# A change to a kernel

A Trainium2 kernel in raw Bass. Each change is traced through the code before it is run; then its result is given, and at the end why.

## The inputs

From the reference program:

~~~python
D_MODEL = 1024
BATCH = 1
SEQ = 1024
DEPTH = 1
N_META = 16
GLA_WIDTH = D_MODEL // 2
GLA_HEADS = 4
GLA_DV = GLA_WIDTH // GLA_HEADS
GLA_DK = GLA_DV // 2
GLA_QK = GLA_HEADS * GLA_DK
GATE_RANK = 16
GATE_NORM = 16.0
CHUNK = 64
SUB = 16
CONV_CH = D_MODEL - GLA_WIDTH
CONV_K = 3
D_FF = 4 * D_MODEL
EPS = 1e-6
PROJ_SIZES = (GLA_QK, GLA_QK, GLA_WIDTH, GLA_WIDTH, GATE_RANK, CONV_CH, CONV_CH, CONV_CH)
PROJ_WIDTH = 2 * GLA_QK + 2 * GLA_WIDTH + GATE_RANK + 3 * CONV_CH
_first_inputs = first_inputs
_narrow_inputs = first_inputs
HEAD_DIM = 64
W_FOX = (D_MODEL * 3 // 8) // HEAD_DIM * HEAD_DIM
N_HEADS_FOX = W_FOX // HEAD_DIM
CONV_CH_2 = D_MODEL // 4
W_DIL = D_MODEL - W_FOX - CONV_CH_2
N_HEADS_DIL = W_DIL // HEAD_DIM
DILATION_PAIRS = ((128, 1), (512, 4), (2048, 16))
CONV_K_2 = 31
FFN_CONV_K = 3
D_FF_2 = ((8 * D_MODEL // 3 + 127) // 128) * 128
Q_BLOCK = 128
OFF_QA = 0
OFF_KA = OFF_QA + W_FOX
OFF_VA = OFF_KA + W_FOX
OFF_FA = OFF_VA + W_FOX
def setup_inputs(seed=0):
    out = dict(first_inputs(seed))
    for name, value in second_inputs(seed + 1).items():
        if name != "x":
            out[name + "_2"] = value
    for name, value in third_inputs(seed + 2).items():
        if name != "x":
            out[name + "_3"] = value
    return out
def setup_inputs(seed=0):
    import zlib
    import numpy as np
    out = dict(_drawn_inputs(seed))
    spreads = {}
    factors = {'norm1_pre_3': 3.638, 'norm1_post_3': 3.91, 'b_pool_3': 3.636}
    for name, (base, spread) in spreads.items():
        noise = np.random.default_rng([zlib.crc32(name.encode()), seed]).standard_normal(out[name].shape)
        drawn = base * np.exp(spread * noise) if base else spread * noise
        out[name] = jnp.asarray(drawn.astype(out[name].dtype))
    for name, factor in factors.items():
        out[name] = (out[name] * factor).astype(out[name].dtype)
    return out
~~~

## The kernel

This version passes the check below. Parts that the changes do not touch are left out, as marked.

~~~python
from contextlib import ExitStack
import numpy as np
import concourse.bass as bass
from concourse import mybir
F = mybir.dt.float32
R = mybir.dt.float32r
BF = mybir.dt.bfloat16
U8 = mybir.dt.uint8
ALU = mybir.AluOpType
ACT = mybir.ActivationFunctionType
AX = mybir.AxisListType
MUL, ADD, SUB, MAX, MIN = ALU.mult, ALU.add, ALU.subtract, ALU.max, ALU.min
P = 128
S = 1024
NMETA = 16
# ... lines 16 to 22 stand in the diff
assert len(EARLY) + len(ROW_AT) == 44
LEVELS = (64, 32, 16, 8, 4, 2, 1)
# ... lines 25 to 28 left out
    at = 0
# ... lines 30 to 39 left out
    def __init__(self, sem, step=1):
        self.sem, self.step, self.n, self.at = sem, step, 0, {}
    def inc(self, *names):
        self.n += self.step
        for name in names:
            assert self.at.get(name, self.n) == self.n, name
            self.at[name] = self.n
        return self.sem, self.step
    def __call__(self, name):
        return self.sem, self.at[name]
    def now(self):
        return self.sem, self.n
# ... lines 52 to 54 left out
    def wait_ge(self, sem, value):
        if value > self.passed.get(sem.name, 0):
            self.passed[sem.name] = value
            self.e.wait_ge(sem, value)
# ... lines 59 to 69 left out
def half(hf):
    return slice(512 * hf, 512 * hf + 512)
def blk(c):
    return slice(P * c, P * c + P)
def stream(d):
    wl = [("gr", d["w_gr"], True)]
    def plan(name, ap, split=True):
        wl.append((name, ap, split))
    def mlp(up, dn, name_up, name_dn, sizes, pairs=False, aux=(), aux_at=()):
# ... lines 79 to 103 left out
    for m in range(4):
        plan(f"cc{m}", d["w_in"][16 + m])
        plan(f"cx{m}", d["w_in"][20 + m])
# ... lines 107 to 113 stand in the diff
    plan("fa", d["w_fa"])
    for n, m in (("vb", 15), ("qb", 9), ("kb", 12), ("va", 6), ("qa", 0), ("ka", 3)):
# ... lines 116 to 122 left out
    mlp("w_up2", "w_down2", "fup", "fdn", [2] + [4] * 5, pairs=True,
        aux=[(f"b{f}", d["w_in3"][f] if f < 12 else d["w_fc1"][f - 12]) for f in range(4, 44)], aux_at=ROW_AT)
# ... lines 125 to 147 left out
def sub(ap, li):
    w, lo = (2 * LEVELS[li], LEVELS[li]) if li < 7 else (2, li - 7)
# ... lines 150 to 182 left out
def build(nc, d, out):
    ctx = ExitStack()
    with ctx:
# ... lines 186 to 188 left out
        XO, HO = base, base + 32768
        GO = HO + 65536
        WO = GO + 65536
        RO = WO + 24576
        TO = RO + 4096
        CO = TO + 12288
        def at(name, off, shape, dt=F):
            return nc.alloc_sbuf_tensor_at(name, list(shape), dt, offset=off)
# ... lines 197 to 203 left out
        def unit(name, region, n, shape, dt=F):
            return at(name, region + 4096 * n, shape, dt)
        X = at("X", XO, [P, 8, S])
        HH, HL = at("HH", HO, [P, 8, S], R), at("HL", HO + 32768, [P, 8, S], R)
        GH, GL = at("GH", GO, [P, 8, S], R), at("GL", GO + 32768, [P, 8, S], R)
# ... lines 209 to 211 left out
        RT = at("RT", RO, [P, S])
        T = [at(f"T{i}", TO + 4096 * i, [P, S]) for i in range(3)]
        ps = [ctx.enter_context(nc.psum_tensor(f"ps{i}", [P, 1024], F)) for i in range(3)]
        misc = ctx.enter_context(nc.psum_tensor("ps3", [P, 1024], F))
# ... lines 216 to 220 left out
        gprod = const("gprod", [P, 16])
# ... lines 222 to 239 left out
        def col(name, i=0, n=1):
            a, m = COLS[name]
            return cols[:, a + i:a + i + n]
# ... lines 243 to 272 left out
        FM, SRD = at("FM", HO + 15 * 4096 + 3456, [P, 2, 4, 2]), at("SRD", HO + 15 * 4096 + 3520, [P, 8])
        SRF = at("SRF", HO + 15 * 4096 + 3552, [P, 8])
# ... lines 275 to 300 left out
        so = GO + 12 * 4096
# ... lines 302 to 304 left out
        BST = at("BST", so + 10752, [P, 8, 6])
        MV = at("MV", so + 10752 + 192, [P, 8, 2])
# ... lines 307 to 312 stand in the diff
        vsc = nc.dram_tensor("vsc", (S, 384), F, kind="Internal").ap()
        msc = nc.dram_tensor("msc", (S, 36), F, kind="Internal").ap()
# ... lines 315 to 321 stand in the diff
        WX = at("WX", GO + 4 * 4096, [P, 1024], R)
        def whi_of(name):
# ... lines 324 to 329 left out
        def wlo_of(name):
            n = int(np.prod(wl[widx[name]][1].shape[1:]))
            return wlo[widx[name] % 4][:, 0:n]
# ... lines 333 to 338 stand in the diff
        def mlp_plan(up, dn, sizes):
            todo = [("up", 0, j) for j in range(sizes[0])]
            for g in range(len(sizes)):
                if g + 1 < len(sizes):
                    todo += [("up", g + 1, j) for j in range(sizes[g + 1])]
                todo += [("dn", g, m) for m in range(8)]
            return todo
        slot = {}
        names = ("pe_done", "act_done", "dve_done", "pool_done")
# ... lines 348 to 354 stand in the diff
        ZB = [(T[1], T[2], None)] + [(T[0], T[1], T[2])] * 3
# ... lines 356 to 384 left out
        def either(name):
            return po(name) if name in po.at else dv(name)
# ... lines 387 to 405 left out
        def tensor(e):
# ... lines 407 to 411 left out
            one, two = rms[:, 8:16], rms[:, 32:40]
            lent = []
            def lend(g):
                lent.append(turn[0] % 3)
                slot[g] = lent[0]
            def returned(g):
                held[lent.pop()] = g
            def take(g):
                if turn[0] % 3 in lent:
                    turn[0] += 1
                n = turn[0] % 3
                turn[0] += 1
                if held[n]:
                    q.wait_ge(*freed(held[n]))
                held[n], slot[g] = g, n
                return ps[n]
            def weights(name, nk, m=P):
                return (whi_of(name).rearrange("p (k m) -> p k m", k=nk), wlo_of(name).rearrange("p (k m) -> p k m", k=nk))
            def begin(name, hi, lo, toks, nk, k0=0, m=P, ks=None, between=None):
# ... lines 431 to 436 left out
                def step(n):
# ... lines 438 to 448 left out
                    first, last = k == ks[0], k == ks[-1]
# ... lines 450 to 459 left out
            def job(name, hi, lo, toks, nk, **more):
                step = begin(name, hi, lo, toks, nk, **more)
                for n in range(nk):
                    step(n)
            def halves(names, hi, lo, toks, nk, k0=0, between=None, along=False):
                parts = []
                for hf in range(2):
                    order = [(n, k) for k in range(nk) for n in range(len(names))] if along else [(n, k) for n in range(len(names)) for k in range(nk)]
                    for n, k in order:
                        if n == len(parts):
                            parts.append((take(names[n]),) + weights(names[n], nk))
                            q.wait_ge(*po("lo " + names[n]))
# ... lines 472 to 474 left out
                        for tok in toks(k0 + k, hf):
                            q.wait_ge(*tok)
                        e.matmul(o_[:, half(hf)], whi_[:, k, :], hi[k0 + k][:, half(hf)], start=k == 0, stop=False)
                        e.matmul(o_[:, half(hf)], whi_[:, k, :], lo[k0 + k][:, half(hf)], start=False, stop=False)
# ... lines 479 to 484 stand in the diff
                for b in range(4):
                    i = e.matmul(misc[:, at_ + b:at_ + b + 1], T[2][:, blk(4 * hf + b)], ones[:, 0:1], start=(b == 0), stop=True, skip_group_check=True)
                i.then_inc(*pe.inc(f"{n} ss{hf}"))
            def spread_half(n, hf, o_, *tok):
# ... lines 489 to 492 left out
                i.then_inc(*pe.inc(f"{n} sp{hf}"))
# ... lines 494 to 524 left out
            def sums(n, last, lastb=None):
                q.wait_ge(*last)
                for b in range(8):
                    i = e.matmul(misc[:, 512 + b:513 + b], T[2][:, blk(b)], ones[:, 0:1], start=(b == 0), stop=True, skip_group_check=True)
                i.then_inc(*pe.inc(n + " ss"))
                if lastb:
                    q.wait_ge(*lastb)
                    for b in range(8):
                        i = e.matmul(misc[:, 520 + b:521 + b], T[1][:, blk(b)], ones[:, 0:1], start=False, stop=True, skip_group_check=True)
                    i.then_inc(*pe.inc(n + " ssb"))
# ... lines 535 to 540 left out
            def spread_misc(g, r, *tok):
                for t in tok:
                    q.wait_ge(*t)
                for b in range(8):
                    i = e.transpose(misc[:, blk(b)], r[:, b:b + 1].broadcast_to([P, P]), ident[:])
                i.then_inc(*pe.inc(g))
# ... lines 547 to 553 left out
            hhs, hls = [HH[:, k, :] for k in range(8)], [HL[:, k, :] for k in range(8)]
# ... lines 555 to 658 left out
            rows = []
            def row(f):
                e.matmul(misc[:, f:f + 1], adat[:, f % 2, :], ones[:, 0:1], start=True, stop=True).then_inc(*pe.inc(f"row{f}"))
            def row_step(n):
                for f in rows:
                    if f == 0:
                        q.wait_ge(*ac("n2 rt"))
# ... lines 666 to 673 stand in the diff
                        spread_misc(norm + " sp", one, dv(norm + " r1"))
                n = 0
                for what, g, j in mlp_plan(up, dn, sizes):
# ... lines 677 to 684 left out
                    elif norm or g < len(sizes) - 1 or j < 6:
# ... lines 686 to 690 left out
                        else:
                            halves([f"{dn}{g}_5", f"{dn}{g}_6", f"{dn}{g}_7"], ghs, gls, lambda k, hf: [po(f"{up}lo{4 * g + k - s_}")], sizes[g], k0=s_, between=tail)
# ... lines 693 to 699 stand in the diff
            job("gg0", hhs, hls, h3, 8)
            q.wait_ge(*dv("mod"))
# ... lines 702 to 1016 left out
            for n_, (t_, tok) in enumerate(((T[2], dv("nf acc5 h1")), (T[1], ac("nf sq6 h1")), (T[0], ac("nf sq7 h1")))):
                q.wait_ge(*tok)
# ... lines 1019 to 1022 left out
        def scalar(e):
# ... lines 1024 to 1027 left out
            def highs(upto):
                while todo and widx[todo[0]] <= upto:
                    name = todo.pop(0)
                    q.wait_ge(*dma[f"w{widx[name] % 4}"](name))
                    if name == "fa1_1":
# ... lines 1033 to 1038 stand in the diff
                        q.wait_ge(*pe(ring[ridx[name] - 2]))
                    e.activation(whi_of(name), raw_of(name), ACT.Copy).then_inc(*ac.inc("hi " + name))
            def behind(name):
                highs(widx[name] + 2)
            def square(n, k, x, *tok):
                for t in tok:
                    q.wait_ge(*t)
                if k == 0:
                    e.activation(T[2][:], x, ACT.Square).then_inc(*ac.inc(f"{n} sq0"))
                else:
                    if k > 2:
                        q.wait_ge(*either(f"{n} acc{k - 2}"))
                    e.activation(T[(k - 1) % 2][:], x, ACT.Square).then_inc(*ac.inc(f"{n} sq{k}"))
# ... lines 1052 to 1055 left out
            def root(n, width, double=False):
                q.wait_ge(*pe(n + (" ssb" if double else " ss")))
                e.activation(rms[:, 0:8], misc[:, 512:520], ACT.Sqrt, scale=1.0 / width, bias=epsc[:]).then_inc(*ac.inc(n + " sd"))
                if double:
                    q.wait_ge(*dv(n + " s2"))
                    e.activation(rms[:, 16:24], rms[:, 16:24], ACT.Sqrt, scale=1.0 / width, bias=epsc[:]).then_inc(*ac.inc(n + " sd2"))
            def to_rt(n, *tok):
                for t in tok:
                    q.wait_ge(*t)
                q.wait_ge(*pe(n + " sp"))
                e.activation(RT[:], misc[:], ACT.Copy).then_inc(*ac.inc(n + " rt"))
# ... lines 1067 to 1073 left out
            def meta_out(name, dst, *tok):
# ... lines 1075 to 1077 left out
                e.activation(dst, misc[0:dst.shape[0], 512:512 + dst.shape[1]], ACT.Copy).then_inc(*ac.inc(name + " meta"))
            def logsig(n, zs, bias, o_abs, *tok):
# ... lines 1080 to 1083 left out
                e.activation(o_abs, o_abs, ACT.Exp, scale=-1.0).then_inc(*ac.inc(n + " exp"))
                q.wait_ge(*ac.now())
                e.activation(o_abs, o_abs, ACT.Ln, bias=onec[0:o_abs.shape[0], :]).then_inc(*ac.inc(n + " ln"))
            def turned(g, dst):
                q.wait_ge(*pe(g))
                return e.activation(dst, v3(ps[slot[g]][:], 8), ACT.Copy)
            def high(n, x, dst, *tok, scale=1.0):
# ... lines 1091 to 1096 stand in the diff
            q.wait_ge(*dma["meta"]("meta"))
            highs(1)
            for n in range(2):
                e.activation(SQM[:, :, n, :], XM[:], ACT.Square).then_inc(*ac.inc("sqm" if n else "sqm0"))
            q.wait_ge(*pe("meta ss"))
            e.activation(st[0:2 * NMETA, 0:1], misc[0:2 * NMETA, 0:1], ACT.Sqrt, scale=1.0 / 1024, bias=epsc[0:2 * NMETA, :]).then_inc(*ac.inc("meta sd"))
# ... lines 1103 to 1132 left out
            def fills(name, only=None):
                for x in FILL.get(name, ()):
# ... lines 1135 to 1149 left out
                    elif x[0] == "front":
                        o_ = ps[slot[f"o{a}"]]
                        s4 = st[:, 4 * (a % 2):4 * (a % 2) + 4]
# ... lines 1153 to 1180 left out
            for m in range(4):
# ... lines 1182 to 1192 left out
                e.activation(T[(8 + m) % 3][:], U[:, 2:], ACT.Copy, scale=col("conv1", 3 * m + 2)).then_inc(*ac.inc(f"c1 {m}"))
# ... lines 1194 to 1198 left out
            high("yh7", T[(8 + 3) % 3][:], Yhi[7], dv("yc3"), pe("o7"))
            e.activation(SC[:], col("c", 0, 8), ACT.Silu).then_inc(*ac.inc("sc"))
# ... lines 1201 to 1210 stand in the diff
                    q.wait_ge(*dv(f"{up}t{f}"))
                    if bias:
# ... lines 1213 to 1215 left out
                    if f >= 8:
                        q.wait_ge(*pe(f"{dn}{f // 4 - 2}_7"))
# ... lines 1218 to 1220 left out
                    e.activation(GH[:, sl, :], t[:], ACT.Copy).then_inc(*ac.inc(f"{up}hi{f}"))
                for what, g, j in mlp_plan(up, dn, sizes):
# ... lines 1223 to 1239 left out
                    else:
# ... lines 1241 to 1243 left out
                        if g == 0 and first_copy:
                            q.wait_ge(*pe(f"{dn}0_{j}"))
                            for t_ in first_copy[1](j):
                                q.wait_ge(*t_)
                            e.activation(X[:, j, :], ps[slot[f"{dn}0_{j}"]][:], ACT.Copy).then_inc(*ac.inc(f"{first_copy[0]} {j}", f"free {dn}0_{j}"))
# ... lines 1249 to 1252 left out
            def after_row(name):
                i = widx[name] + 1
# ... lines 1255 to 1265 stand in the diff
            behind("gv0")
            def gate(m):
# ... lines 1268 to 1271 left out
                e.activation(YC[:, m, :], UC[:, m, 30:], ACT.Identity, scale=col("conv2", 31 * m + 30), bias=col("conv2_b", m)).then_inc(*ac.inc(f"yc{m}"))
# ... lines 1273 to 1584 left out
        def vector(e):
            q = Waits(e)
            def tt(o, a, b, op, *names):
                e.tensor_tensor(o, a, b, op).then_inc(*dv.inc(*names))
            def stt(o, a, s_, b, op0, op1, *names):
                e.scalar_tensor_tensor(out=o, in0=a, scalar=s_, in1=b, op0=op0, op1=op1).then_inc(*dv.inc(*names))
# ... lines 1591 to 1595 left out
            def low(n, x, g, hi, dst):
                q.wait_ge(*ac(n.replace("hl", "hh")))
                e.scalar_tensor_tensor(out=dst, in0=x, scalar=g, in1=hi.bitcast(F), op0=MUL, op1=SUB).then_inc(*dv.inc(n))
            def square_sum(n, k):
                if k == 0:
                    return
                q.wait_ge(*ac(f"{n} sq{k}"))
                if k > 1:
                    q.wait_ge(*either(f"{n} acc{k - 1}"))
                e.tensor_tensor(T[2][:], T[2][:], T[(k - 1) % 2][:], ADD).then_inc(*dv.inc(f"{n} acc{k}"))
# ... lines 1606 to 1705 left out
            def fills(name, only=None):
                for x in FILL.get(name, ()):
# ... lines 1708 to 1738 left out
                    elif x[0] == "front":
                        s4 = st[:, 4 * (a % 2):4 * (a % 2) + 4]
# ... lines 1741 to 1792 left out
            def to_x(name, m, *names):
                q.wait_ge(*pe(name))
                tt(X[:, m, :], ps[slot[name]][:], X[:, m, :], ADD, "free " + name, *names)
# ... lines 1796 to 1817 stand in the diff
                    t = T[f % 3]
                    q.wait_ge(*pe(f"{up}{f}"))
                    if f > 2:
                        q.wait_ge(*po(f"{up}lo{f - 3}"))
# ... lines 1822 to 1829 left out
                for what, g, j in mlp_plan(up, dn, sizes):
# ... lines 1831 to 1833 left out
                    if what == "up":
# ... lines 1835 to 1841 left out
                        elif f == 2 and not norm:
                            q.wait_ge(*ac("nx rt"))
# ... lines 1844 to 1855 left out
                            on_last(j - 1)
                if norm:
# ... lines 1858 to 1867 stand in the diff
            q.wait_ge(*dv.now())
# ... lines 1869 to 1871 left out
            q.wait_ge(*ac("n3 rt"))
# ... lines 1873 to 2297 left out
        def gpsimd(e):
# ... lines 2299 to 2302 left out
            def lows(upto):
                while todo and widx[todo[0]] <= upto:
                    name = todo.pop(0)
                    q.wait_ge(*ac("hi " + name))
                    e.tensor_tensor(wlo_of(name), raw_of(name), whi_of(name).bitcast(F), SUB).then_inc(*po.inc("lo " + name))
            def behind(name):
                lows(widx[name] + 2)
            def tt(o, a, b, op, *names):
                e.tensor_tensor(o, a, b, op).then_inc(*po.inc(*names))
            def square_sum(n, k):
                q.wait_ge(*ac(f"{n} sq{k}"))
                if k > 1:
                    q.wait_ge(*either(f"{n} acc{k - 1}"))
                tt(T[2][:], T[2][:], T[(k - 1) % 2][:], ADD, f"{n} acc{k}")
            def low(n, x, hi, dst, tok):
                q.wait_ge(*tok)
                tt(dst, x, hi.bitcast(F), SUB, n)
# ... lines 2320 to 2339 left out
            for m in range(4):
                for n in ("cc", "cx", "cb"):
                    behind(f"{n}{m}")
                    for x in FILL.get(f"{n}{m}", ()):
                        if x[0] == "back":
                            c = x[1]
                            low(f"yl c{c}a", SGC[:, c % 2, 0:2], GH[:, 0:2, blk(c)], GH[:, 4:6, blk(c)], ac(f"yh c{c}"))
# ... lines 2347 to 2354 stand in the diff
                for t in tok:
                    q.wait_ge(*t)
                tt(w_, w_, vec.unsqueeze(2).broadcast_to([P, 8, P]), MUL, name)
            def mlp(up, dn, sizes, step=None, late=1):
                n = 0
                for what, g, j in mlp_plan(up, dn, sizes):
# ... lines 2361 to 2365 left out
                    if what == "up" and 4 * g + j >= late:
# ... lines 2367 to 2378 stand in the diff
                q.wait_ge(*dma[f"x{k}"]("spill1"))
# ... lines 2380 to 2485 left out
        def sync(e):
            q = Waits(e)
            w_todo = list(range(len(wl)))
            def load(sem_name, o, i, name):
                e.dma_start(o, i).then_inc(*dma[sem_name].inc(name))
            def loads(upto):
                while w_todo and w_todo[0] <= upto:
                    j = w_todo.pop(0)
                    name, ap, sp_ = wl[j]
                    if j >= 4:
                        n0, _, sp0 = wl[j - 4]
# ... lines 2497 to 2501 left out
            def behind(name):
                loads(widx[name] + 4)
# ... lines 2504 to 2558 left out
            q.wait_ge(*dv("c1 3"))
            for k in (6, 7):
# ... lines 2561 to 2577 stand in the diff
            q.wait_ge(*ac("vbT2"))
            load("vs", vsc.rearrange("(b p) c -> p b c", p=P), VB[:], "vs")
# ... lines 2580 to 2652 left out
        (pe, ac, dv, po), dma = counts(Draft)
# ... lines 2654 to 2656 left out
        (pe, ac, dv, po), dma = counts(Count)
# ... lines 2658 to 2696 left out
    a["w_ada"] = tiles(g["w_ada_3"])
# ... lines 2698 to 2782 left out
~~~

## The check

Each version is built for the chip and then run in the instruction-level simulator with its race detector on. The run must end, and the outputs must be finite and agree with the reference within bounds. A version can fail by a data race, a semaphore race, a deadlock, NaN or inf, wrong values, a read of memory that it has not written, or a refusal by the build. The simulator fills memory that was never written with NaN and refuses most reads of bytes that still belong to an earlier tile. The race detector takes semaphore waits and drains, with what follows from them, as order. Queue order serves between TensorE's matmuls and transposes, except in the row-tile case below; on another engine it does not order a compute instruction's write after an earlier compute instruction's read, whatever the distance. It also counts as data races, when nothing orders them, two engines on one PSUM bank and 32-partition quadrant, reads included; two matmuls from different row tiles of one tiling mode into one bank and quadrant; and two Pool instructions in which different Q7 cores both read or both write the same 16 partitions, the cores being counted from each operand's start partition. A wait on an engine's compute instruction covers its earlier compute instructions. Most reads of SBUF or PSUM bytes last written under another tensor's name are refused, padding included.

## Change 1, to the kernel above

~~~diff
--- before.py
+++ after.py
@@ -16,7 +16,8 @@
 EPS = 1e-6
 FF2 = 2816
 NPAIR = FF2 // 128
-ADA_AT = sorted([n for n in range(4, 88) if (n - 4) % 12 in (0, 1, 2, 5, 7, 9)] + [15, 27, 39, 51, 63, 75])
+ADAS = [[3 * (n // 2) + i for i in ((0, 1) if n % 2 == 0 else (2,))] for n in range(32)]
+PARTS = ("p1", "p5", "p6", "p2", "p7", "p4", "p3")
 EARLY = ("qa1", "qa2", "ka0", "ka1")
 ROW_AT = [n for n in range(2, 62) if n < 5 or 14 <= n < 53 and (n - 14) % 12 < 3
           or n >= 18 and (n - 18) % 12 in range(1, 7) or n == 61]
@@ -107,7 +108,13 @@
         plan(f"cb{m}", d["w_in"][12 + m])
     for m in range(8):
         plan(f"wo{m}", d["w_out"][m])
-    mlp("w_up", "w_down", "up", "dn", [4] * 8, aux=[(f"ada{m}", d["w_ada"][m]) for m in range(48)], aux_at=ADA_AT)
+    for m in range(32):
+        plan(f"up{m}", d["w_up"][m])
+    for n in range(32):
+        g, m = divmod(n, 8)
+        plan(f"dn{g}_{m}", d["w_down"][m, :, 1024 * g:1024 * g + 1024])
+        for f in ADAS[n]:
+            plan(f"ada{f}", d["w_ada"][f], split=False)
     w = d["w_in2"]
     for n, m in (("gg0", 20), ("gv0", 18), ("gg1", 21), ("gv1", 19)):
         plan(n, w[m])
@@ -307,6 +314,16 @@
         RV = at("RV", so + 10752 + 256, [P, 8])
         PBI = at("PBI", so + 10752 + 288, [P, 4])
         XR = unit("XR", HO, 0, [P, 8, S])
+        OAT = {"p1": HO + 32768, "p5": HO + 49152, "p6": HO, "p4": HO + 16384, "p2": GO, "p7": GO + 16384, "p3": GO + 32768}
+        OH = {p: at(f"OH{p}", OAT[p], [P, 4, 512], R) for p in PARTS}
+        OL = {p: at(f"OL{p}", OAT[p] + 8192, [P, 4, 512], R) for p in PARTS}
+        OF = {p: at(f"OF{p}", OAT[p] + 8192, [P, 4, 512]) for p in PARTS}
+        so = GO + 12 * 4096
+        SF = {p: [at(f"SF{p}{i}", so + 2048 * (2 * j + i), [P, 512]) for i in range(2)] for j, p in enumerate(("p5", "p6", "p3"))}
+        SL = {p: [at(f"SL{p}{i}", so + 2048 * (2 * j + i), [P, 512], R) for i in range(2)] for j, p in enumerate(("p5", "p6", "p3"))}
+        TX = unit("TX", GO, 15, [P, S])
+        HF, GF = unit("HF", HO, 8, [P, 8, S]), unit("GF", GO, 8, [P, 8, S])
+        hsc = nc.dram_tensor("hsc", (32, P, S), F, kind="Internal").ap()
         ysc = nc.dram_tensor("ysc", (P, 8, S), F, kind="Internal").ap()
         sgsc = nc.dram_tensor("sgsc", (P, 4, S), F, kind="Internal").ap()
         xsc = nc.dram_tensor("xsc", (P, 8, S), F, kind="Internal").ap()
@@ -315,7 +332,7 @@
         csc = nc.dram_tensor("csc", (6, S), F, kind="Internal").ap()
         wl = stream(d)
         widx = {name: i for i, (name, ap, sp_) in enumerate(wl)}
-        cut = [name for name, ap, sp_ in wl if sp_]
+        cut = [name for name, ap, sp_ in wl if sp_ and not (name[:2] == "up")]
         cidx = {name: i for i, name in enumerate(cut)}
         ring = [name for name in cut if name != "fa1_1"]
         ridx = {name: i for i, name in enumerate(ring)}
@@ -333,6 +350,22 @@
         def raw_of(name):
             n = int(np.prod(wl[widx[name]][1].shape[1:]))
             return raw[widx[name] % 4][:, 0:n]
+        wb = ridx["wo6"] % 2
+        WH = [at(f"WH{i}", WO + 16384 + 4096 * ((wb + i // 2) % 2) + 2048 * (i % 2), [P, 512], R) for i in range(4)]
+        def pair_of(t, n):
+            return (f"{t}{2 * n}", f"{t}{2 * n + 1}")
+        def part(t, n, p):
+            a, b = pair_of(t, n)
+            if p in SF:
+                return SF[p][n % 2][:], SL[p][n % 2][:]
+            name, h = {"p1": (a, 0), "p2": (a, 1), "p7": (b, 0), "p4": (b, 1)}[p]
+            return raw_of(name)[:, half(h)], wlo_of(name)[:, half(h)]
+        def corners(t, n):
+            xz, yw = ps[slot[t + " xz"]], ps[slot[t + " yw"]]
+            return xz[:, half(0)], xz[:, half(1)], yw[:, half(0)], yw[:, half(1)]
+        TB = [TX, T[1], T[0], T[2]]
+        def hidden(n):
+            return TB[2 * (n % 2)], TB[2 * (n % 2) + 1]
         metas = ["gr", "k0", "k1"] + [f"v{m}" for m in range(4)] + [f"{n}{m}" for m in range(4) for n in ("cc", "cx")]
         def mt_of(name):
             return MT[name not in ("gr", "k0", "k1")][:, 0:16 if name == "gr" else P]
@@ -348,7 +381,7 @@
         dnames = (["const", "meta", "mask", "wg", "sgl0", "sgl1", "vs", "cs", "cn0", "cn1", "cn2", "v4", "v16", "b3", "out"]
                   + [f"x{k}" for k in range(8)] + [f"w{k}" for k in range(4)] + [f"sg{k}" for k in range(4)]
                   + [f"yc{k}" for k in range(4)] + [f"yl{k}" for k in range(4)] + ["ml", "mn"]
-                  + [f"xr{k}" for k in range(8)])
+                  + [f"xr{k}" for k in range(8)] + [f"h{k}" for k in range(4)] + [f"hr{k}" for k in range(16)])
         sems = {n: sem(n) for n in names} | {n: sem("d_" + n) for n in dnames}
         def counts(kind):
             return [kind(sems[n]) for n in names], {n: kind(sems[n], 16) for n in dnames}
@@ -479,6 +512,32 @@
                         i = e.matmul(o_[:, half(hf)], wlo_[:, k, :], hi[k0 + k][:, half(hf)], start=False, stop=k == nk - 1)
                         if k == nk - 1:
                             i.then_inc(*pe.inc(names[n] if hf else names[n] + " h0"))
+            def fast(t, n, ready=None, between=None):
+                bx, bz, by, bw = corners(t, n)
+                bank = {"p1": bx, "p2": bx, "p5": bz, "p3": bz, "p6": by, "p7": by, "p4": bw}
+                for j, p in enumerate(PARTS):
+                    w = 7 * n + j
+                    q.wait_ge(*po(f"{t}lo {n} {p}"))
+                    if p == "p2":
+                        q.wait_ge(*ac(f"{t}s {n}"))
+                    elif p == "p7":
+                        q.wait_ge(*dv(f"{t}u2 {n}"))
+                    elif p == "p3":
+                        q.wait_ge(*dv(f"{t}c22a {n}"))
+                    elif n:
+                        q.wait_ge(*dv({"p1": f"{t}c11 {n - 1}", "p5": f"{t}c12a {n - 1}", "p6": f"{t}u3 {n - 1}", "p4": f"{t}c21a {n - 1}"}[p]))
+                    wh, wl_ = WH[w % 4][:].rearrange("p (k m) -> p k m", k=4), part(t, n, p)[1].rearrange("p (k m) -> p k m", k=4)
+                    for k in range(4):
+                        if between:
+                            between(p, k)
+                        if ready:
+                            for tok in ready(p, k):
+                                q.wait_ge(*tok)
+                        e.matmul(bank[p], wh[:, k, :], OH[p][:, k, :], start=k == 0 and p not in ("p2", "p7", "p3"), stop=False, skip_group_check=True)
+                        e.matmul(bank[p], wh[:, k, :], OL[p][:, k, :], start=False, stop=False, skip_group_check=True)
+                        i = e.matmul(bank[p], wl_[:, k, :], OH[p][:, k, :], start=False, stop=k == 3, skip_group_check=True)
+                    freed_ = {"p2": pair_of(t, n)[:1], "p4": pair_of(t, n)[1:]}.get(p, ())
+                    i.then_inc(*pe.inc(f"{t}{n} {p}", *freed_))
             def sums_half(n, hf, at_, *tok):
                 for t in tok:
                     q.wait_ge(*t)
@@ -666,8 +725,8 @@
                     q.wait_ge(*dv(f"red ada{f}"))
                     row(f)
                 rows.clear()
-                if n in ADA_AT:
-                    rows.append(ADA_AT.index(n))
+                if n >= 0:
+                    rows.extend(ADAS[n])
             def mlp(up, dn, sizes, htok, norm=None, nlast=None, step=None):
                 def norm_in(k):
                     if k == 5:
@@ -693,7 +752,23 @@
                         if step:
                             step(n)
                     n += 1
-            mlp("up", "dn", [4] * 8, lambda k: [dv(f"hl2 {k}")], "n2", dv("n2 acc7"), step=row_step)
+            take("up xz")
+            take("up yw")
+            def ready2(p, k):
+                return [po(f"o1l {k}")] if p == "p1" else [dv(f"o2l {k}")] if p == "p2" else [po(f"o{p[1]}l {k}")]
+            def norm2(p, k):
+                if (p, k) == ("p6", 2):
+                    sums("n2", dv("n2 acc7"))
+                elif (p, k) == ("p7", 2):
+                    spread_misc("n2 sp", one, dv("n2 r1"))
+            for n in range(16):
+                fast("up", n, ready=None if n else ready2, between=None if n else norm2)
+            for n in range(32):
+                g, j = divmod(n, 8)
+                if (g, j) == (3, 0):
+                    lend("n3 sq")
+                job(f"dn{g}_{j}", ghs if g % 2 else hhs, gls if g % 2 else hls, lambda k: [either(f"dnl {8 * g + k}")], 8)
+                row_step(n)
             row_step(-1)
             def h3(k):
                 return [dv(f"hl3 {k}")]
@@ -1033,6 +1108,8 @@
                         q.wait_ge(*pe("wo30"))
                     elif name == "fa2_7_7":
                         q.wait_ge(*pe("fa1_31"))
+                    elif name in ("dn0_0", "dn0_1"):
+                        q.wait_ge(*pe("up15 p7" if name == "dn0_0" else "up15 p3"))
                     elif name in ("fdn0_6", "fupa6"):
                         q.wait_ge(*pe("fdn0_3" if name == "fdn0_6" else "fdn0_4"))
                     elif ridx[name] >= 2:
@@ -1091,6 +1168,35 @@
                 for t in tok:
                     q.wait_ge(*t)
                 e.activation(dst, x, ACT.Copy, scale=scale).then_inc(*ac.inc(n))
+            def fast_hi(t, w, *tok):
+                n, p = w // 7, PARTS[w % 7]
+                a, b = pair_of(t, n)
+                if p in ("p1", "p2"):
+                    q.wait_ge(*dma[f"w{widx[a] % 4}"](a))
+                elif p == "p4":
+                    q.wait_ge(*dma[f"w{widx[b] % 4}"](b))
+                else:
+                    q.wait_ge(*dv(f"{t}s{p[1]} {n}"))
+                for x in tok:
+                    q.wait_ge(*x)
+                if w > 3:
+                    q.wait_ge(*pe(f"{t}{(w - 4) // 7} {PARTS[(w - 4) % 7]}"))
+                e.activation(WH[w % 4][:], part(t, n, p)[0], ACT.Copy).then_inc(*ac.inc(f"{t}hi {n} {p}"))
+            def operands2(k):
+                q.wait_ge(*dv(f"x2 {k}"))
+                if k == 0:
+                    q.wait_ge(*dv("yl7"))
+                    q.wait_ge(*pe("cb3"))
+                g = col("norm_mlp", k)
+                if k < 4:
+                    high(f"o1f {k}", X[:, k, half(0)], OF["p1"][:, k, :], scale=g)
+                    high(f"o1h {k}", X[:, k, half(0)], OH["p1"][:, k, :], scale=g)
+                square("n2", k, X[:, k, :])
+                if k < 4:
+                    high(f"o5h {k}", OF["p5"][:, k, :], OH["p5"][:, k, :], dv(f"o5f {k}"))
+                else:
+                    high(f"o6h {k - 4}", OF["p6"][:, k - 4, :], OH["p6"][:, k - 4, :], dv(f"o6f {k - 4}"))
+                    high(f"o4h {k - 4}", OF["p4"][:, k - 4, :], OH["p4"][:, k - 4, :], dv(f"o4f {k - 4}"))
             highs(0)
             q.wait_ge(*dv("tm"))
             e.activation(HM[:, :, 0, :], TM[:], ACT.Copy).then_inc(*ac.inc("hmh"))
@@ -1201,10 +1307,62 @@
             for m in range(8):
                 behind(f"wo{m}")
                 if m:
-                    high(f"hh2 {m - 1}", X[:, m - 1, :], HH[:, m - 1, :], dv(f"x2 {m - 1}"), dv("yl7"), pe("cb3"), scale=col("norm_mlp", m - 1))
-                    square("n2", m - 1, X[:, m - 1, :])
-            high("hh2 7", X[:, 7, :], HH[:, 7, :], dv("x2 7"), scale=col("norm_mlp", 7))
-            square("n2", 7, X[:, 7, :])
+                    operands2(m - 1)
+                if m == 7:
+                    fast_hi("up", 0, pe("wo6"))
+                    fast_hi("up", 1, pe("wo6"))
+            operands2(7)
+            for i in range(4):
+                high(f"o2h {i}", X[:, i + 4, half(0)], OH["p2"][:, i, :], pe("wo7"), scale=col("norm_mlp", i + 4))
+            fast_hi("up", 2, pe("wo7"))
+            for i in range(4):
+                high(f"o3f {i}", X[:, i + 4, half(1)], OF["p3"][:, i, :], scale=col("norm_mlp", i + 4))
+            fast_hi("up", 3, pe("wo7"))
+            def spilled(t, n, hf):
+                return dma[f"h{2 * (n % 2) + hf}"](f"{t}h {2 * n + hf}")
+            def fast_s(t, n):
+                q.wait_ge(*pe(f"{t}{n} p1"))
+                if n > 1:
+                    q.wait_ge(*spilled(t, n - 2, 1))
+                elif n == 0:
+                    q.wait_ge(*dv("n2 acc6"))
+                else:
+                    q.wait_ge(*pe("n2 ss"))
+                e.activation(hidden(n)[1][:, half(1)], corners(t, n)[0], ACT.Copy).then_inc(*ac.inc(f"{t}s {n}"))
+            def fast_square(t, n, hf):
+                x = hidden(n)[hf]
+                q.wait_ge(*dv(f"{t}c21 {n}" if hf else f"{t}c12 {n}"))
+                q.wait_ge(*dv(f"{t}c22 {n}"))
+                e.activation(x[:], x[:], ACT.Square).then_inc(*ac.inc(f"{t}sq {2 * n + hf}"))
+            for n in range(16):
+                for j in range(7):
+                    if 7 * n + j + 3 > 3 and 7 * n + j + 3 < 112:
+                        fast_hi("up", 7 * n + j + 3)
+                    if n and j == 0:
+                        fast_square("up", n - 1, 1)
+                    elif j == 1:
+                        fast_s("up", n)
+                        if n:
+                            fast_square("up", n - 1, 0)
+                    if (n, j) == (0, 2):
+                        root("n2", 1024)
+                    elif (n, j) == (0, 3):
+                        for i in range(4):
+                            high(f"o7h {i}", OF["p7"][:, i, :], OH["p7"][:, i, :], dv(f"o7f {i}"))
+                        for i in range(4):
+                            high(f"o3h {i}", X[:, i + 4, half(1)], OH["p3"][:, i, :], scale=col("norm_mlp", i + 4))
+                    elif (n, j) == (0, 4):
+                        to_rt("n2")
+                    if (n, j) == (15, 4):
+                        for k in range(4):
+                            high(f"dnh {k}", HF[:, k, :], HH[:, k, :], dma[f"hr{k}"](f"hr {k}"), pe("up15 p6"))
+                    elif (n, j) == (15, 5):
+                        highs(widx["dn0_0"])
+                    elif (n, j) == (15, 6):
+                        for k in range(4, 8):
+                            high(f"dnh {k}", HF[:, k, :], HH[:, k, :], dma[f"hr{k}"](f"hr {k}"), pe("up15 p4"))
+            fast_square("up", 15, 1)
+            fast_square("up", 15, 0)
             def mlp(up, dn, sizes, norm, pre, bias=None, first_copy=None, after=None, on_last=None, rt_free=()):
                 def drain(f):
                     t = T[f % 3]
@@ -1255,11 +1413,20 @@
                 if i < len(wl) and not wl[i][2]:
                     highs(i + 2)
             def on_last3(m):
-                high(f"hh3 {m}", X[:, m, :], HH[:, m, :], dv(f"dn x7 {m}"), *([pe("up31")] if m == 0 else []), scale=gprod[:, m:m + 1])
+                high(f"hh3 {m}", X[:, m, :], HH[:, m, :], dv(f"dn x3 {m}"), *([pe("dn2_7")] if m == 0 else []), scale=gprod[:, m:m + 1])
                 if m == 0:
-                    q.wait_ge(*po("uplo31"))
+                    q.wait_ge(*dma["h3"]("uph 31"))
                 square_off("n3", m, X[:, m, :])
-            mlp("up", "dn", [4] * 8, "n2", [pe("wo7")], after=after_row, on_last=on_last3)
+            for n in range(32):
+                g, j = divmod(n, 8)
+                highs(widx[f"dn{(n + 1) // 8}_{(n + 1) % 8}"] if n < 31 else widx["gg0"])
+                if g < 3:
+                    f = 8 * g + 8 + j
+                    k = 8 * (1 - g % 2) + j
+                    high(f"dnh {f}", (HF if g % 2 else GF)[:, j, :], (HH if g % 2 else GH)[:, j, :], dma[f"hr{k}"](f"hr {f}"))
+                elif j:
+                    on_last3(j - 1)
+            on_last3(7)
             behind("gg0")
             root("n3", 1024, double=True)
             to_rt("n3")
@@ -1796,22 +1963,103 @@
             def weigh(n, m, g):
                 q.wait_ge(*dv.now())
                 low(f"{n} {m}", X[:, m, :], g, HH[:, m, :], HL[:, m, :])
+            def fast_sums(t, n):
+                a, b = pair_of(t, n)
+                q.wait_ge(*dma[f"w{widx[a] % 4}"](a))
+                q.wait_ge(*dma[f"w{widx[b] % 4}"](b))
+                if n > 1:
+                    q.wait_ge(*pe(f"{t}{n - 2} p3"))
+                a1, a2, b1, b2 = raw_of(a)[:, half(0)], raw_of(a)[:, half(1)], raw_of(b)[:, half(0)], raw_of(b)[:, half(1)]
+                s1, s2, s4 = (SF[p][n % 2][:] for p in ("p5", "p6", "p3"))
+                tt(s1, b1, b2, ADD, f"{t}s5 {n}")
+                tt(b1, b1, a1, SUB, f"{t}s7 {n}")
+                q.wait_ge(*dv(f"{t}s5 {n}"))
+                tt(s2, s1, a1, SUB, f"{t}s6 {n}")
+                q.wait_ge(*dv.now())
+                tt(s4, a2, s2, SUB, f"{t}s3 {n}")
+            def finish(o, x, hf, relu, *names):
+                if relu:
+                    stt(o, x, 0.0, RT[:, half(hf)], MAX, MUL, *names)
+                else:
+                    tt(o, x, RT[:, half(hf)], MUL, *names)
+            def fast_step(t, n, p, relu, last=False):
+                bx, bz, by, bw = corners(t, n)
+                ha, hb = hidden(n)
+                q.wait_ge(*pe(f"{t}{n} {p}"))
+                if p == "p6":
+                    q.wait_ge(*ac(f"{t}s {n}"))
+                    if n > 1:
+                        q.wait_ge(*dma[f"h{2 * (n % 2)}"](f"{t}h {2 * n - 4}"))
+                    tt(ha[:, half(1)], hb[:, half(1)], by, ADD, f"{t}u2 {n}")
+                elif p == "p2":
+                    finish(ha[:, half(0)], bx, 0, relu, f"{t}c11 {n}")
+                elif p == "p7":
+                    tt(hb[:, half(0)], hb[:, half(1)], by, ADD, f"{t}u3 {n}")
+                    q.wait_ge(*dv.now())
+                    tt(hb[:, half(1)], hb[:, half(0)], bz, ADD, f"{t}c22a {n}")
+                    q.wait_ge(*dv.now())
+                    finish(hb[:, half(1)], hb[:, half(1)], 1, relu, f"{t}c22 {n}")
+                elif p == "p4":
+                    tt(hb[:, half(0)], hb[:, half(0)], bw, ADD, f"{t}c21a {n}", *([f"free {t} yw"] if last else []))
+                    q.wait_ge(*dv.now())
+                    finish(hb[:, half(0)], hb[:, half(0)], 0, relu, f"{t}c21 {n}")
+                elif p == "p3":
+                    tt(ha[:, half(1)], ha[:, half(1)], bz, ADD, f"{t}c12a {n}", *([f"free {t} xz"] if last else []))
+                    q.wait_ge(*dv.now())
+                    finish(ha[:, half(1)], ha[:, half(1)], 1, relu, f"{t}c12 {n}")
+            def operand5(k):
+                q.wait_ge(*ac(f"o1f {k}"))
+                stt(OF["p5"][:, k, :], X[:, k, half(1)], col("norm_mlp", k), OF["p1"][:, k, :], MUL, SUB, f"o5f {k}")
             for m in range(8):
                 q.wait_ge(*dma[f"x{m}"]("load2"))
+                if m == 7:
+                    square_sum("n2", 6)
+                    fast_sums("up", 0)
                 to_x(f"wo{m}", m, f"x2 {m}")
-                if m:
-                    weigh("hl2", m - 1, col("norm_mlp", m - 1))
+                if 0 < m < 5:
+                    operand5(m - 1)
+                if m > 3:
+                    g = col("norm_mlp", m)
+                    q.wait_ge(*dv.now())
+                    stt(OF["p6"][:, m - 4, :], X[:, m, half(1)], g, OF["p5"][:, m - 4, :], MUL, SUB, f"o6f {m - 4}")
+                    q.wait_ge(*dv.now())
+                    stt(OF["p4"][:, m - 4, :], X[:, m, half(0)], g, OF["p6"][:, m - 4, :], MUL, SUB, f"o4f {m - 4}")
+                if 0 < m < 7:
                     square_sum("n2", m - 1)
-            weigh("hl2", 7, col("norm_mlp", 7))
             square_sum("n2", 7)
+            for i in range(4):
+                q.wait_ge(*ac(f"o2h {i}"))
+                stt(OL["p2"][:, i, :], X[:, i + 4, half(0)], col("norm_mlp", i + 4), OH["p2"][:, i, :].bitcast(F), MUL, SUB, f"o2l {i}")
+            for i in range(4):
+                q.wait_ge(*ac(f"o3f {i}"))
+                stt(OF["p7"][:, i, :], X[:, i, half(1)], col("norm_mlp", i), OF["p3"][:, i, :], MUL, SUB, f"o7f {i}")
+            for n in range(16):
+                if n == 0:
+                    factors("n2")
+                elif n < 15:
+                    fast_sums("up", n + 1)
+                fast_step("up", n, "p6", True)
+                if n == 0:
+                    fast_sums("up", 1)
+                    q.wait_ge(*ac("n2 rt"))
+                fast_step("up", n, "p2", True)
+                fast_step("up", n, "p7", True)
+                if n == 15:
+                    for k in range(4, 8):
+                        if k == 6:
+                            fast_step("up", n, "p4", True, last=True)
+                        q.wait_ge(*ac(f"dnh {k}"))
+                        tt(HL[:, k, :], HF[:, k, :], HH[:, k, :].bitcast(F), SUB, f"dnl {k}")
+                else:
+                    fast_step("up", n, "p4", True)
+                fast_step("up", n, "p3", True, last=n == 15)
             def row_sum(name, f, *tok):
                 q.wait_ge(*po(name))
                 for t in tok:
                     q.wait_ge(*t)
                 e.tensor_reduce(adat[:, f % 2, :], raw_of(name).rearrange("p (k m) -> p m k", k=8), AX.X, ADD).then_inc(*dv.inc("red " + name))
             def row_step(n):
-                if n in ADA_AT:
-                    f = ADA_AT.index(n)
+                for f in ADAS[n]:
                     row_sum(f"ada{f}", f, *([pe(f"row{f - 2}")] if f > 1 else []))
             def mlp(up, dn, sizes, norm, x_name, on_last, bias=False, step=None, first=None):
                 def drain(f):
@@ -1858,10 +2106,19 @@
                     on_last(7)
             def on_last3(m):
                 if m == 0:
-                    q.wait_ge(*pe("up31"))
+                    q.wait_ge(*dma["h1"]("uph 29"))
+                    q.wait_ge(*dma["h2"]("uph 30"))
                 weigh("hl3", m, gprod[:, m:m + 1])
                 square_sums("n3", m, gsq[:, m:m + 1])
-            mlp("up", "dn", [4] * 8, "n2", "dn x", on_last3, step=row_step)
+            for n in range(32):
+                g, j = divmod(n, 8)
+                if g:
+                    q.wait_ge(*dv(f"dn x{g - 1} {j}"))
+                to_x(f"dn{g}_{j}", j, f"dn x{g} {j}")
+                row_step(n)
+                if g == 3 and j:
+                    on_last3(j - 1)
+            on_last3(7)
             q.wait_ge(*pe("row47"))
             tt(mod[:], misc[:, 0:48], col("b_ada", 0, 48), ADD, "mod")
             factors("n3", double=True)
@@ -2347,8 +2604,45 @@
                             low(f"yl c{c}", SGC[:, c % 2, 2:4], GH[:, 2:4, blk(c)], GL[:, 2:4, blk(c)], ac(f"yh c{c}"))
                     for k in {"cc3": (4, 5), "cx3": (6,)}.get(f"{n}{m}", ()):
                         low(f"yl{k}", YR[:, k - 4, :], Yhi[k], Ylo[k], ac(f"yh{k}"))
+            def fast_lo(t, w):
+                n, p = w // 7, PARTS[w % 7]
+                x, o = part(t, n, p)
+                q.wait_ge(*ac(f"{t}hi {n} {p}"))
+                if p in ("p1", "p4", "p5"):
+                    q.wait_ge(*dv(f"{t}s6 {n}"))
+                elif p in ("p2", "p6"):
+                    q.wait_ge(*dv(f"{t}s3 {n}"))
+                e.tensor_tensor(o, x, WH[w % 4][:].bitcast(F), SUB).then_inc(*po.inc(f"{t}lo {n} {p}"))
+            def operand_low(p, i, *tok):
+                for t in tok:
+                    q.wait_ge(*t)
+                low(f"o{p[1]}l {i}", OF[p][:, i, :], OH[p][:, i, :], OL[p][:, i, :], ac(f"o{p[1]}h {i}"))
             for m in range(8):
                 behind(f"wo{m}")
+                if 0 < m < 5:
+                    operand_low("p1", m - 1, dv(f"o5f {m - 1}"))
+                if m > 4:
+                    operand_low("p5", m - 5, dv(f"o6f {m - 5}"))
+                    operand_low("p6", m - 5, dv(f"o4f {m - 5}"))
+                    operand_low("p4", m - 5)
+            fast_lo("up", 0)
+            fast_lo("up", 1)
+            operand_low("p5", 3, dv("o6f 3"))
+            operand_low("p6", 3, dv("o4f 3"))
+            operand_low("p4", 3)
+            fast_lo("up", 2)
+            fast_lo("up", 3)
+            for i in range(4):
+                operand_low("p7", i)
+            fast_lo("up", 4)
+            fast_lo("up", 5)
+            for i in range(4):
+                operand_low("p3", i, dv(f"o7f {i}"))
+            for w in range(6, 112):
+                fast_lo("up", w)
+            for k in range(4):
+                low(f"dnl {k}", HF[:, k, :], HH[:, k, :], HL[:, k, :], ac(f"dnh {k}"))
+            lows(widx["dn0_0"])
             def row_tile(name, vec, *tok):
                 w_ = raw_of(name).rearrange("p (k m) -> p k m", k=8)
                 q.wait_ge(*dma[f"w{widx[name] % 4}"](name))
@@ -2367,12 +2661,13 @@
                         for f in (range(late + 1) if 4 * g + j == late else [4 * g + j]):
                             sl = 4 * (f // 4 % 2) + f % 4
                             low(f"{up}lo{f}", T[f % 3][:], GH[:, sl, :], GL[:, sl, :], ac(f"{up}hi{f}"))
-            def row_step(n, name):
-                if n in ADA_AT:
-                    f = ADA_AT.index(n)
+            for n in range(32):
+                g, j = divmod(n, 8)
+                lows(widx[f"dn{(n + 1) // 8}_{(n + 1) % 8}"] if n < 31 else widx["gg0"])
+                if g < 3:
+                    low(f"dnl {8 * g + 8 + j}", (HF if g % 2 else GF)[:, j, :], (HH if g % 2 else GH)[:, j, :], (HL if g % 2 else GL)[:, j, :], ac(f"dnh {8 * g + 8 + j}"))
+                for f in ADAS[n]:
                     row_tile(f"ada{f}", SC[:], ac("sc"))
-                    lows(widx[name] + 3)
-            mlp("up", "dn", [4] * 8, row_step)
             behind("gg0")
             behind("gv0")
             for k in range(8):
@@ -2561,17 +2856,33 @@
                 load(f"x{k}", X[:, k, :], d["xT"][:, k, :], "load2")
             for m in range(8):
                 behind(f"wo{m}")
-            n = 0
-            for what, g, j in mlp_plan("up", "dn", [4] * 8):
-                name = f"up{4 * g + j}" if what == "up" else f"dn{g}_{j}"
-                behind(name)
-                if n in ADA_AT:
-                    behind(f"ada{ADA_AT.index(n)}")
-                n += 1
-                if what == "dn" and g == 7 and j:
-                    q.wait_ge(*dv(f"dn x7 {j - 1}"))
+            def spill(t, n, hf):
+                q.wait_ge(*ac(f"{t}sq {2 * n + hf}"))
+                load(f"h{2 * (n % 2) + hf}", hsc[2 * n + hf], hidden(n)[hf][:], f"{t}h {2 * n + hf}")
+            def reload(t, f, k, *tok):
+                for x in tok:
+                    q.wait_ge(*x)
+                q.wait_ge(*dma[f"h{f % 4}"](f"{t}h {f}"))
+                load(f"hr{k}", (HF if k < 8 else GF)[:, k % 8, :], hsc[f], f"hr {f}")
+            for n in range(16):
+                if n == 15:
+                    for k in range(8):
+                        reload("up", k, k, pe("up15 p1" if k < 4 else "up15 p5"))
+                loads(widx["up0"] + 2 * n + 4)
+                loads(widx["up0"] + 2 * n + 5)
+                spill("up", n, 1)
+                spill("up", n, 0)
+            for n in range(32):
+                g, j = divmod(n, 8)
+                behind(f"dn{g}_{j}")
+                for f in ADAS[n]:
+                    behind(f"ada{f}")
+                if g < 3:
+                    reload("up", 8 * g + 8 + j, 8 * (1 - g % 2) + j, pe("up15 p3"), dma["h0"]("uph 28"), *([pe(f"dn{g - 1}_7")] if g else []))
+                elif j:
+                    q.wait_ge(*dv(f"dn x3 {j - 1}"))
                     load(f"x{j - 1}", xsc[:, j - 1, :], X[:, j - 1, :], "spill1")
-            q.wait_ge(*dv("dn x7 7"))
+            q.wait_ge(*dv("dn x3 7"))
             load("x7", xsc[:, 7, :], X[:, 7, :], "spill1")
             for name in ("gg0", "gv0", "gg1", "gv1", "fa", "vb0", "vb1", "vb2"):
                 behind(name)
~~~

### Trace

1. Hunks in order.
   - `ADAS` replaces `ADA_AT`.
   - The stream becomes up0..31, then dn with ada tiles.
   - New names are laid over HO and GO: OH, OF, OL, SF, SL, TX, HF, GF. DRAM `hsc` is added.
   - `cut` drops the up weights. WH gives four 2 KiB slots in the two whi tiles. `part`, `corners` and `hidden` are added, with semaphores h0..3 and hr0..15.
   - TensorE gets `fast`, seven products per tile pair into four banks, then 32 down jobs.
   - ScalarE gets `fast_hi`, `operands2`, `fast_s`, `fast_square`.
   - VectorE gets `fast_sums`, `fast_step`, `operand5`.
   - GpSimd gets `fast_lo`, `operand_low`.
   - Sync gets `spill` and `reload`.

2. Is the algebra right? With a1, a2, b1, b2 as weight quarters:
   - s5 = b1+b2, s7 = b1-a1, s6 = s5-a1, s3 = a2-s6.
   - Operands are o5 = x12-x11, o6 = x22-o5, o4 = x21-o6, o7 = x12-x22, o3 = x22.
   - bx = P1 then +P2 gives C11. u2 = P1+P6, and u3 = P1+(P6+P7).
   - c22a = u3+P5, c21a = u3+P4, c12a = u2+(P5+P3).
   - The signs of s7 and o7 are both flipped, and o4 is flipped where `c21a` adds. The values agree with Winograd's form.

3. PSUM. Each half of a `ps` tile is 512 fp32, one 2 KiB bank, so bx, bz, by and bw are separate banks.
   - `start` is true at k=0 for p1, p5, p6, p4 only. p2, p3 and p7 add to bits already set, as the Trainium skill's PSUM page describes for a matmul without `first_mm`.
   - p2 waits on `s n`, p7 on `u2 n`, p3 on `c22a n`. In the next trip p1 waits on `c11`, p5 on `c12a`, p6 on `u3`, p4 on `c21a`.
   - Every read of a bank precedes the next write by a wait. Closed for n=0, 7 and 15.

4. Layout in bytes.
   - OAT blocks are 16384 each: p6 HO+0, p4 +16384, p1 +32768, p5 +49152; p2 GO+0, p7 +16384, p3 +32768.
   - SF takes GO+49152..61440 and TX GO+61440..65536. There is no overlap inside the set.
   - OL lies on OF, and `low` reads OF at the addresses it overwrites. Closed.

5. WH slots: w%4, with `fast_hi` waiting on product w-4.
   - For w=4 (n=0, p7) that is `up0 p1`.
   - The matmul of w-4 waits on its `lo`, so the GpSimd reader of WH is finished too.
   - dn0_0 and dn0_1 wait on `up15 p7` (w=109) and `up15 p3` (w=111). Both whi tiles have then drained, since PE completes in order.

6. In-place weight lows. Could `fast_lo` overwrite a quarter the sums still need?
   - p1, p4 and p5 wait on `s6`. s5, s7 and s6 are then complete as readers of a1, b2 and s1.
   - p2 and p6 wait on `s3`, the last reader of a2 and s2.
   - p7's high part waits on `s7`. Closed on the GpSimd side.

7. Inside `fast_sums` on VectorE the lines are:
   - `tt(s1, b1, b2, ADD, f"{t}s5 {n}")`
   - `tt(b1, b1, a1, SUB, f"{t}s7 {n}")`
   - `q.wait_ge(*dv(f"{t}s5 {n}"))`

   The first reads `raw_of(b)[:, half(0)]`, 512 fp32 per partition. The second writes those same 2048 bytes. Does anything stand between them? `tt` only issues and increments, and the wait on s5 comes after the write is issued. For n=0, up1's raw slot is read by s5 and written by s7 with no wait or drain between. The same holds at n=7 and at n=15.

8. Can another chain order s7 after s5? The waits before s5 are the weight DMAs for a and b and, for n>1, `up{n-2} p3`. All precede both instructions, so none can carry s5's completion. The stated check says queue order on an engine other than TensorE does not order a write after an earlier read, whatever the distance. The Trainium skill's Vector page speaks of a pipeline flush but warns that it is not a visibility fence for same-engine dependences. The write after read is therefore unordered on every trip.

9. Comparison inside the same hunk. `u3` reads hb half 1, and `c22a` does not write it but reads the new half 0 after `dv.now()`. `c22a` then writes half 1 behind that wait, so that pair is ordered. `c21a` followed by `finish` also has `dv.now()`. Only the s5/s7 pair lacks a wait.

10. `fast_sums("up", 0)` runs at m=7 before `to_x("wo7")`, writing GO+49152, +53248 and +57344. Does wo7 still read there? The placement of Yhi/Ylo is left out. No `pe("wo7")` wait precedes these writes, so a second race is possible but not shown.

11. Spill and reload.
    - `hidden(n)` alternates (TX, T1) and (T0, T2).
    - u2 for n>1 waits on the h spill of 2n-4, and `fast_s` on that of 2n-3. Semaphore h{f%4} matches 2*(n%2)+hf, with one DMA in flight on each.
    - At n=15 the HF reloads into p1's and p5's bytes wait on those products. HH 0..3 waits on p6 and HH 4..7 on p4.
    - GF reloads wait on `up15 p3` and `uph 28`, the last read of TX. Closed.

12. Deadlock. up30 and up31 are requested by sync at n=13, before the n=15 reload waits. `take("up xz")` and `take("up yw")` release through `c12a` and `c21a` of n=15. HL 4,5 before p4's step needs `hr4` and `hr5`, which wait on `up15 p5`, and their highs on p4. No cycle is visible.

13. Weighing. The likely fault is the unordered s7 write over s5's read in the first call of `fast_sums`, present in every schedule. Values would probably still be right, since the later instruction trails the earlier one, so a race report is the expected first failure. The possible overlap in step 10 falls in the same class. The forecast is a data race.

Verdict before the run: it fails with a data race (chance of passing: 10 in 100).

### Result

The version failed with a data race.

~~~text
RaceCondition: Single-core race (core 0)
WRITE(SFp50_185) without proper synchronization with prior op READ(GL_53) which is PE instruction #2313, but this WRITE is only synchronized with PE instructions through #2287.
Prior Instruction I-11498 :  PE Matmult out=[dt.float32@ps2_set:[[1024, 128], [1, 512]]] in=[dt.float32r@GL_53_set+4096:[[8192, 128], [1, 512]], dt.float32r@whi0_62_set+512:[[1024, 128], [1, 128]]] start_tensor_calc=False stop_tensor_calc=False tile_size=(128, 128) tile_position=(0, 0) 
Current Instruction I-4658 : DVE TensorTensor wait:S[d_w2]>=144 out=[dt.float32@SFp50_185_set:[[512, 128], [1, 512]]] in=[dt.float32@raw2_56_set:[[1024, 128], [1, 512]], dt.float32@raw2_56_set+512:[[1024, 128], [1, 512]]] op=AluOpType.add  update:S[dve_done]++1
~~~

## Trying a fix

Step 10 names it: SFp50_185 starts at GO+49152, byte 16384 of GL_53, which PE #2313 (likely `wo7`) still reads; DVE knows PE only through #2287. `pe("wo7")` must precede the sums. Step 7's missing wait between s5 and s7 is mended too.

~~~diff
--- before.py
+++ after.py
@@ -1973,6 +1973,6 @@
                 s1, s2, s4 = (SF[p][n % 2][:] for p in ("p5", "p6", "p3"))
                 tt(s1, b1, b2, ADD, f"{t}s5 {n}")
+                q.wait_ge(*dv(f"{t}s5 {n}"))
                 tt(b1, b1, a1, SUB, f"{t}s7 {n}")
-                q.wait_ge(*dv(f"{t}s5 {n}"))
                 tt(s2, s1, a1, SUB, f"{t}s6 {n}")
                 q.wait_ge(*dv.now())
@@ -2015,4 +2015,5 @@
                 if m == 7:
                     square_sum("n2", 6)
+                    q.wait_ge(*pe("wo7"))
                     fast_sums("up", 0)
                 to_x(f"wo{m}", m, f"x2 {m}")
~~~

The wait orders all first-pair SF writes after the last output product, which `to_x("wo7")` awaited anyway; nothing printed makes that product depend on the sums, so no cycle arises. The moved wait puts s7 after s5's read and still precedes s6. Semaphore counts stay unchanged. The remaining risk is a later race or value error in the large change that this stop hid, above all in omitted lines. Chance of passing: 75 in 100.

The patched version deadlocked.

~~~text
DeadlockException: Deadlock detected!
simulate(): machine quiescent with 56 timeline(s) still parked — deadlock:
  core 0 I-13168: parked on DeviceAcquire { device: Engine { engine: PE, component: WAIT_STAGE }, role: OTHER, parts: DeviceParts { mask: 65535, mode: 0 } }
  core 0 I-13168: parked on SemWait { wait: SyncWait { sync_type: semaphore, id: 102, ant_name: Some("dve_done"), wait_mode: sem_ge_imm, wait_value: Some(418), wait_reg: None }, receive_overhead_ns: 29 }
  core 0 I-13170: parked on DeviceAcquire { device: Engine { engine: PE, component: WAIT_STAGE }, role: OTHER, parts: DeviceParts { mask: 65535, mode: 0 } }
  core 0 I-13172: parked on DeviceAcquire { device: Engine { engine: PE, component: WAIT_STAGE }, role: OTHER, parts: DeviceParts { mask: 65535, mode: 0 } }
[cut]
~~~

### A second try, on top of the first

The run reports no race any more; the first fault is gone and likely hid this one. The message, cut after I-13172, parks PE on `dve_done` 418, likely `red ada0` in `row_step(1)`. For n=0 sync calls `behind("ada0")`, which loads the tile four places on, dn0_2, into ada0's own raw slot; it likely must await `red ada0`. Only afterwards would it reload hidden block 8. GpSimd needs `dnh 8` for `low(f"dnl {8 * g + 8 + j}"` before it reaches `row_tile`; ScalarE needs `hr 8` for `dnh 8`; VectorE needs `row_tile` for `red ada0`. So sync waits on itself. The change's order in sync's 32-job loop sets it off. A repair must issue the reload before loads that await the ada tiles; moving it in sync leaves the compute orders alone.

~~~diff
--- before.py
+++ after.py
@@ -2877,6 +2877,4 @@
                 g, j = divmod(n, 8)
                 behind(f"dn{g}_{j}")
-                for f in ADAS[n]:
-                    behind(f"ada{f}")
                 if g < 3:
                     reload("up", 8 * g + 8 + j, 8 * (1 - g % 2) + j, pe("up15 p3"), dma["h0"]("uph 28"), *([pe(f"dn{g - 1}_7")] if g else []))
@@ -2884,4 +2882,6 @@
                     q.wait_ge(*dv(f"dn x3 {j - 1}"))
                     load(f"x{j - 1}", xsc[:, j - 1, :], X[:, j - 1, :], "spill1")
+                for f in ADAS[n]:
+                    behind(f"ada{f}")
             q.wait_ge(*dv("dn x3 7"))
             load("x7", xsc[:, 7, :], X[:, 7, :], "spill1")
~~~

Before a reload sync now awaits only the current down product, whose weights were split one trip earlier, and the earlier ada tiles. GpSimd can then finish its low and scale the ada tiles, and VectorE's `red` can free their slots, so the printed cycle opens in all three reloading groups. Names and counts stay. The remaining risk is a race or a wrong value beyond the point this run reached, or a slot wait in left-out lines. Chance of passing: 77 in 100.

The patched version passed the check.

The pass bears out both orders, which stand in printed lines: `pe("wo7")` before the first sums, and the reload before the ada loads. That the load into ada0's slot awaits `red ada0` was a guess at left-out lines, and that `dve_done` 418 is `red ada0` was a guess too, from a message that was cut. "A repair must" is false: by the printed lines `row_tile` ahead of `low` on GpSimd opens the same cycle; it was not run. "awaits only" omits `up15 p3`, `uph 28` and the block's own spill, on which `reload` waits. Overlap of the first sums with wo7 is given up. The moved s5 wait was not tested alone, and nothing ran on a chip.

## Why change 1 failed

Two rules decide the case. By the check, a write on one engine needs a semaphore path from the last reader on another. Before the change, the mlp wrote its hidden tiles over this region only behind a wait on its own up product, which PE issued after wo7. The change writes the weight sums there with weight DMAs as their newest condition, and those DMAs say nothing of `wo7`. The first sums for p6 and p3 had no wait on `wo7` either.

The second rule is that an engine's stream blocks at its first unmet wait, so a wait must not stand ahead of work that its own fulfilment needs. Before the change no hidden block had to come back from `hsc`.

The Trainium skill's overview calls unsynced access to the same memory a real hazard, so a chip could feed wo7 wrong operands; not run.

The trace in hindsight. The class of the first failure was right, the cause wrong. Steps 7, 8 and 13 decided on s5/s7.

- Step 13 does not hold where it rests the expected first failure on the s7 write: the message names the write of s5 itself. No run shown reports the s5/s7 pair, and the patched version has a wait there, so the runs do not test step 8's conclusion, "The write after read is therefore unordered on every trip". By the check's stated rule it stands.
- Step 12 is false: "No cycle is visible". It follows HL and the up loads, but not sync's `behind` on the ada tiles ahead of `reload`. The second run deadlocked, and the patched version, with that order turned round, passed.
- Step 9 is false where it says that `c22a` "does not write" hb half 1: its output is `hb[:, half(1)]`, as the step's next sentence says. The wait before it does order the pair.
- Step 13 also leaves step 10 as merely "possible"; the message reports it.

Step 10 found the real place, correctly giving +49152, +53248 and +57344 and the missing `pe("wo7")`, but rested on the left-out Yhi/Ylo placement. The message shows a PE read of GL there.

To carry over. When new scratch tiles are laid over a region that an earlier matmul stage reads, take each first write and find the wait, direct or through a chain, that covers the last matmul reading those bytes. A wait on the previous output tile's matmuls is not enough if the next tile reads the same operands. Then walk one trip of every engine's stream in order, and check that no load waiting for a slot stands ahead of a transfer that the slot's own release needs.
